# A change to a kernel

A Trainium2 kernel in Tile. Each change is traced through the code before it is run; then its result is given, and at the end why.

## The inputs

From the reference program:

~~~python
D_MODEL = 1024
BATCH = 1
SEQ = 256
DEPTH = 2
F32 = jnp.float32
GRID_W = 64
CTX_LEN = 256
EPS = 1e-6
LRU_WIDTH = D_MODEL // 2
LRU_BLOCKS = 8
LRU_BLOCK = LRU_WIDTH // LRU_BLOCKS
LRU_C = 8.0
CONV_W = 4
CONV_PAD = (2, 1)
GLA_HEADS = 4
GLA_DK = 64
GLA_DV = 128
GLA_KEY = GLA_HEADS * GLA_DK
GLA_VAL = GLA_HEADS * GLA_DV
GLA_RANK = 16
GLA_TAU = 16.0
GLA_CHUNK = 64
MIX_WIDTH = LRU_WIDTH + GLA_VAL
EVEN_SPLITS = (LRU_WIDTH, LRU_WIDTH, GLA_KEY, GLA_KEY, GLA_VAL, GLA_VAL, GLA_RANK, GLA_RANK)
EVEN_IN = sum(EVEN_SPLITS)
ATT_HEADS = 8
KV_HEADS = 2
Q_PER_KV = ATT_HEADS // KV_HEADS
HEAD_DIM = 128
ROPE_THETA = 10000.0
Q_BLOCK = 128
QKV_SPLITS = (ATT_HEADS * HEAD_DIM, KV_HEADS * HEAD_DIM, KV_HEADS * HEAD_DIM)
QKV_WIDTH = sum(QKV_SPLITS)
N_GROUPS = 4
EXPERTS_PER_GROUP = 4
N_EXPERTS = N_GROUPS * EXPERTS_PER_GROUP
EXPERT_HIDDEN = 512
TOP_K = 2
kernel_name = "hybrid_rglru_gla_gqa_hmoe_dit"
~~~

The reference program's inputs, by name, type and shape:

~~~text
x: float32 [1, 256, 1024]
c: float32 [1, 1024]
ctx: float32 [1, 256, 1024]
c_ctx: float32 [1024]
norm1: float32 [2, 1024]
norm2: float32 [2, 1024]
w_ada: float32 [2, 1024, 6144]
b_ada: float32 [2, 6144]
ev_w_in: float32 [1, 1024, 2592]
ev_conv_w: float32 [1, 4, 512]
ev_conv_b: float32 [1, 512]
ev_lru_wa: float32 [1, 2, 8, 64, 64]
ev_lru_ba: float32 [1, 2, 512]
ev_lru_wi: float32 [1, 2, 8, 64, 64]
ev_lru_bi: float32 [1, 2, 512]
ev_lru_lam: float32 [1, 2, 512]
ev_gla_wg: float32 [1, 2, 16, 256]
ev_gla_bg: float32 [1, 2, 256]
ev_gla_norm: float32 [1, 128]
ev_w_out: float32 [1, 1024, 1024]
od_w_qkv: float32 [1, 1024, 1536]
od_q_norm: float32 [1, 128]
od_k_norm: float32 [1, 128]
od_w_o: float32 [1, 1024, 1024]
moe_wg: float32 [2, 1024, 4]
moe_bg: float32 [2, 4]
moe_we: float32 [2, 1024, 16]
moe_be: float32 [2, 16]
moe_w1: float32 [2, 16, 1024, 512]
moe_w3: float32 [2, 16, 1024, 512]
moe_w2: float32 [2, 16, 512, 1024]
~~~

## The kernel

This version passes the check below. Parts that the changes do not touch are left out, as marked.

~~~python
from contextlib import ExitStack
import numpy as np
import concourse.bass as bass
import concourse.tile as tile
from concourse import mybir
from concourse._compat import with_exitstack
from concourse.masks import make_identity
F32 = mybir.dt.float32
F32R = mybir.dt.float32r
BF16 = mybir.dt.bfloat16
I32 = mybir.dt.int32
AF = mybir.ActivationFunctionType
# ... lines 13 to 16 left out
P = 128
D = 1024
KD = D // P
NTOK = 512
EPS = 1e-6
NE = 16
FAR = 16384.0
HEADS = 4
# ... lines 25 to 34 stand in the diff
    nc = tc.nc
    act, dve, pool, pe, sp = nc.scalar, nc.vector, nc.gpsimd, nc.tensor, nc.sync
    const = ctx.enter_context(tc.tile_pool(name="const", bufs=1))
    rt = ctx.enter_context(tc.tile_pool(name="rt", bufs=1))
    raw_p = ctx.enter_context(tc.tile_pool(name="raw", bufs=N_RAW))
    split_p = ctx.enter_context(tc.tile_pool(name="split", bufs=N_SPLIT))
    acc_p = ctx.enter_context(tc.tile_pool(name="acc", bufs=N_ACC, space=PSUM))
    aux_p = ctx.enter_context(tc.tile_pool(name="aux", bufs=3, space=PSUM))
    ada_p = ctx.enter_context(tc.tile_pool(name="ada", bufs=1, space=PSUM))
    dram = ctx.enter_context(tc.tile_pool(name="dram", bufs=1, space=DRAM))
# ... lines 45 to 48 left out
        return acc_p.tile([P, 512], F32, tag="acc", name="acc")
    def aux():
        return aux_p.tile([P, 512], F32, tag="aux", name="aux")
    order, where = [], {}
    slots = [(raw_p, "raw")] * N_RAW
    def plan(key, src):
        where[key] = len(order)
        order.append((key, src))
# ... lines 57 to 59 left out
    def ada_src(l, j, k):
        return I["w_ada"][l].rearrange("(p k) n -> p k n", k=KD)[:, k, j * 2048:(j + 1) * 2048]
    loaded = {}
    state = {"next": 0, "turn": 0}
    def feed(key):
        i = where[key]
        while state["next"] < min(len(order), i + len(slots)):
            k, src = order[state["next"]]
            pl, tag = slots[state["turn"] % len(slots)]
            r = pl.tile([P, 2048], F32, tag=tag, name="raw")
            sp.dma_start(r, src)
# ... lines 71 to 83 left out
    for b in range(2):
        for h in (1, 0):
            plan(("w_out", b, h), I["w_out"][b, :, h * 2048:(h + 1) * 2048])
            for _ in range(min(ADA_PER, len(ada_left))):
                plan(("ada", *ada_left[0]), ada_src(*ada_left.pop(0)))
    for a in ada_left:
        plan(("ada", *a), ada_src(*a))
    def w13(n, l, e, h):
        w = I[("w1", "w3")[n]][l, e].rearrange("(p k) n -> p (k n)", k=KD)
        plan((n, l, e, h), w[:, h * 2048:(h + 1) * 2048])
    def w2_(l, e, h):
        w = I["w2"][l, e].rearrange("(p k) n -> p (k n)", k=4)
# ... lines 96 to 104 left out
    for b in (2, 0, 1):
        plan_unit("w_qkv", I["w_qkv"], b)
    for b in range(2):
        plan_unit("w_o", I["w_o"], b)
# ... lines 109 to 115 left out
                w2_(1, e + o, h)
    ident = const.tile([P, P], F32, name="ident")
    make_identity(nc, ident)
    cv = const.tile([P, KD, 2], F32, name="cv")
    sp.dma_start(cv, I["cvec"])
    n1c = const.tile([P, 2, KD], F32, name="n1c")
# ... lines 122 to 136 stand in the diff
        v = const.tile([P, n], F32, tag="rs_v", name="rs_v", bufs=4)
        t = const.tile([P, n], F32, tag="rs_t", name="rs_t", bufs=4)
        dve.tensor_scalar(v, ssum, scale, EPS, op0=ALU.mult, op1=ALU.add)
        pool.tensor_tensor(dst, v, half_neg[:, 0:n], op=ALU.pow)
        dve.tensor_tensor(t, dst, dst, op=ALU.mult)
        dve.scalar_tensor_tensor(t, t, -0.5, v, op0=ALU.mult, op1=ALU.mult)
        dve.scalar_tensor_tensor(dst, t, 1.5, dst, op0=ALU.add, op1=ALU.mult)
    ada_ps = {}
    def ada_step(l, j, k):
        if k == 0:
            ada_ps["ps"] = ada_p.tile([P, 512], F32, tag="ada", name="ada")
# ... lines 148 to 154 stand in the diff
    ada_todo = [(l, j, k) for l in range(2) for j in range(3) for k in range(KD)]
    def ada_go(n):
        for _ in range(min(n, len(ada_todo))):
            ada_step(*ada_todo.pop(0))
    def ada_cols(l):
        ps = aux()
        for q in range(4):
            pe.transpose(ps[:, q * P:(q + 1) * P], mod[:, q * P:(q + 1) * P], ident)
        v = ps.rearrange("p (q c r) -> p q c r", q=4, c=4)
        r0 = 6 * l
        A1 = const.tile([P, KD, 2], F32, name=f"A1{l}")
        B1 = const.tile([P, KD, 2], F32, name=f"B1{l}")
        for h in range(2):
            n = n1c[:, l, 4 * h:4 * h + 4].unsqueeze(2).to_broadcast([P, 4, 2])
            dve.scalar_tensor_tensor(A1[:, 4 * h:4 * h + 4, :], v[:, :, 2 + h, r0:r0 + 2], 1.0, n,
# ... lines 170 to 185 stand in the diff
        dve.scalar_tensor_tensor(n2, mod, 1.0, n2, op0=ALU.add, op1=ALU.mult)
        return n2
    def split(src, on_act=True):
        hi = split_p.tile([P, 1024], F32R, tag="hi", name="whi")
        lo = split_p.tile([P, 1024], F32R, tag="lo", name="wlo")
        with tc.high_priority():
            if on_act:
                act.activation(hi, src, AF.Copy)
            else:
                dve.tensor_copy(hi, src)
            dve.tensor_tensor(lo, src, hi.bitcast(F32), op=ALU.subtract)
        return hi, lo
    def mm3(ps, a, b, first, last):
        pe.matmul(ps, a[0], b[0], start=first, stop=False)
        pe.matmul(ps, a[0], b[1], start=False, stop=False)
        pe.matmul(ps, a[1], b[0], start=False, stop=last)
    def unit_cols(name, b, hT, done, tokens_still, tiles=range(4), halves=(0, 1), after=None, on_act=True):
        hh, hl = hT
        pss = {m: acc() for m in tiles}
        for n, h in enumerate(halves):
            raw = feed((name, b, h))
            for q in range(2):
                wh, wl = split(raw[:, q * 1024:(q + 1) * 1024], on_act)
                for m in tiles:
                    for kk in range(2):
                        k = 4 * h + 2 * q + kk
                        first, last = n + q + kk == 0, n + q + kk == 3
                        tok = slice(m * P, (m + 1) * P)
                        if tokens_still:
                            w = [x[:, kk * 512:(kk + 1) * 512] for x in (wh, wl)]
                            mm3(pss[m], (hh[:, k, tok], hl[:, k, tok]), w, first, last)
                        else:
                            w = [x[:, kk * 512 + m * P:kk * 512 + (m + 1) * P] for x in (wh, wl)]
                            mm3(pss[m], w, (hh[:, k, :], hl[:, k, :]), first, last)
                    if n + q == 2:
                        done(m, pss[m])
# ... lines 222 to 228 stand in the diff
        hlo = hp.tile([P, KD, NTOK], F32R, tag="hlo", name="hlo")
        for t in range(4):
            jk = split_p.tile([P, D], F32R, tag="hi", name="jk")
            act.activation(jk, xres[:, t, :], AF.Square, accum_out=ss[:, t:t + 1])
            rsqrt(rs[:, t:t + 1], ss[:, t:t + 1], 1, 1.0 / D)
        xn = []
        for t in range(4):
            x = xres[:, t, :] if l == 0 else hp.tile([P, D], F32, tag="x4", name=f"xn{t}", bufs=4)
            dve.tensor_scalar(x, xres[:, t, :], rs[:, t:t + 1], None, op0=ALU.mult)
            xn.append(x)
        xts = []
        for k in range(KD):
# ... lines 241 to 247 stand in the diff
            ada_go(KD)
        A1, B1 = ada_cols(l)
        for k, xt in enumerate(xts):
            for i, sl in ((1, slice(0, 256)), (0, slice(256, 512))):
                dve.tensor_scalar(xt[:, sl], xt[:, sl], A1[:, k, i:i + 1], B1[:, k, i:i + 1],
                                  op0=ALU.mult, op1=ALU.add)
            act.activation(hhi[:, k, :], xt, AF.Copy)
            dve.tensor_tensor(hlo[:, k, :], xt, hhi[:, k, :].bitcast(F32), op=ALU.subtract)
        return hhi, hlo
# ... lines 257 to 263 left out
    def load_router():
        sp.dma_start(rwt, I["rw"])
        sp.dma_start(rbt, I["rb"])
        sp.dma_start(summer, I["summer"])
        sp.dma_start(pri, I["pri"])
        sp.dma_start(iota, I["iota"])
        sp.dma_start(tid, I["tid"])
        pool.memset(tri, 1.0)
        pool.affine_select(tri[:, 0, :], tri[:, 0, :], pattern=[[1, P]], compare_op=ALU.is_gt, fill=0.0,
                           base=0, channel_multiplier=-1)
    h2d = {l: dram.tile([(4, 2)[l] * P, D], F32, name=f"h2d{l}") for l in range(2)}
# ... lines 275 to 281 stand in the diff
            return rt.tile([P, NT, *shape], F32, tag=name, name=name)
        n2 = scale2(tmp, l)
        A2, B2 = {}, {}
        pl = aux()
# ... lines 286 to 293 stand in the diff
            x = xres[:, t0 + t, :]
            ss, rs = (rt.tile([P, 1], F32, tag=f"r2{n}{t}", name="r2") for n in range(2))
            jk = split_p.tile([P, D], F32R, tag="hi", name="jk")
            act.activation(jk, x, AF.Square, accum_out=ss)
            rsqrt(rs, ss, 1, 1.0 / D)
            h2 = h2_of(t)
            R.h2.append(h2)
            hv = h2.rearrange("q (k p) -> q p k", k=KD)
            for n in range(2):
                a = tmp("xa2")
                dve.scalar_tensor_tensor(a, x[:, n * 512:(n + 1) * 512], rs, A2[i][n], op0=ALU.mult, op1=ALU.mult)
                dve.tensor_tensor(hv[:, n * 64:(n + 1) * 64, :], a.rearrange("q (p k) -> q p k", k=KD),
                                  B2[i][n].rearrange("q (p k) -> q p k", k=KD), op=ALU.add)
            if l == 0:
                sp.dma_start(h2d[l][t * P:(t + 1) * P, :], h2)
            for hf in range(2):
                ps = aux()
                for kk in range(4):
                    k = 4 * hf + kk
                    pe.transpose(ps[:, kk * P:(kk + 1) * P], h2[:, k * P:(k + 1) * P], ident)
                hT = tmp("h2T")
                act.activation(hT, ps, AF.Copy)
                for kk in range(4):
                    pe.matmul(pl[32 * kk:32 * kk + 32, t * P:(t + 1) * P], rwt[:, l, 4 * hf + kk, :],
                              hT[:, kk * P:(kk + 1) * P], start=(hf == 0), stop=(hf == 1))
        ls = tmp("ls")
        act.activation(ls[:, 0:NTK], pl[:, 0:NTK], AF.Copy)
        pt = aux()
        for t in range(NT):
            pe.matmul(pt[:, t * 32:(t + 1) * 32], ls[:, t * P:(t + 1) * P], summer, start=True, stop=True)
        lg = st("lg", 20)
        dve.tensor_tensor(lg, pt[:, 0:NT * 32].rearrange("p (t e) -> p t e", t=NT)[:, :, 0:20],
                          rbt[:, l:l + 1, :].to_broadcast([P, NT, 20]), op=ALU.add)
        pri3 = pri.unsqueeze(1).to_broadcast([P, NT, 4])
# ... lines 328 to 346 left out
        e2 = st("e2", 4)
# ... lines 348 to 374 left out
        R.cnt = rt.tile([P, 1], I32, tag="cnti", name="cnti")
        dve.tensor_reduce(cnt, pp[:, 64:64 + NE], axis=AX.X, op=ALU.max)
        dve.tensor_copy(R.cnt, cnt)
        def prepare():
# ... lines 379 to 381 left out
            for k in range(2):
# ... lines 383 to 385 left out
                row = rt.tile([P, NT], F32, tag=f"dst{k}", name=f"dst{k}")
# ... lines 387 to 406 left out
        R.M, R.pos, R.wq, R.prepare, R.tables = M, pos, wq, prepare, tables
# ... lines 408 to 417 left out
    def spare(l, wk, d4, e, jx, jw):
# ... lines 419 to 427 left out
        for hf in range(2):
            ps = aux()
            for kk in range(4):
                k = 4 * hf + kk
                pe.transpose(ps[:, kk * P:(kk + 1) * P], xg[:, k * P:(k + 1) * P], ident)
            act.activation(xT[:, hf * 512:(hf + 1) * 512], ps, AF.Copy)
        he = wk.tile([P, 4, P], F32, tag="he", name="hev")
        for m in range(4):
            ps = aux()
            for n, w in enumerate((I["w1"], I["w3"])):
                wt = d4("wv")
                src = w[l, bass.ds(e, 1)].rearrange("o (p k) n -> (o p) k n", k=KD)
                sp.dma_start(wt.rearrange("p (k n) -> p k n", k=KD), src[:, :, m * P:(m + 1) * P])
# ... lines 441 to 443 left out
            sl = wk.tile([P, 512], F32, tag="sl", name="slv")
            act.activation(sl[:, 0:P], ps[:, 0:P], AF.Silu)
            dve.tensor_tensor(he[:, m, :], sl[:, 0:P], ps[:, P:2 * P], op=ALU.mult)
        ps = aux()
        for k in range(4):
            pe.transpose(ps[:, k * P:(k + 1) * P], he[:, k, :], ident)
        hT = wk.tile([P, 512], F32, tag="sl", name="hTv")
        act.activation(hT, ps, AF.Copy)
        y = d4("yv")
        for m in range(4):
            wt = d4("wv")
            src = I["w2"][l, bass.ds(e, 1)].rearrange("o (k p) n -> (o p) k n", p=P)
            sp.dma_start(wt.rearrange("p (k n) -> p k n", k=4), src[:, :, m * 256:(m + 1) * 256])
            ps = aux()
            for k in range(4):
                pe.matmul(ps[:, 0:256], hT[:, k * P:(k + 1) * P], wt[:, k * 256:(k + 1) * 256],
                          start=(k == 0), stop=(k == 3))
            act.activation(y[:, m * 256:(m + 1) * 256], ps[:, 0:256], AF.Copy, scale=cw)
        scatter(l, ci[:, 1:2], y)
    for t in range(4):
        src = I["ctx"] if t < 2 else I["x"]
        sp.dma_start(xres[:, t, :], src[(t % 2) * P:(t % 2 + 1) * P, :])
# ... lines 466 to 481 stand in the diff
    sp4, nsp4, e_, w_, w2s, s_ = (const.tile([P, 4, 2], F32, name=f"lam{n}") for n in range(6))
    act.activation(e_, lam, AF.Abs)
    act.activation(e_, e_, AF.Exp, scale=-1.0)
    dve.tensor_scalar(w_, e_, 2.0, None, op0=ALU.add)
    dve.reciprocal(w_, w_)
# ... lines 487 to 489 left out
    for n in (13, 11, 9, 7, 5, 3, 1):
        dve.tensor_tensor(s_, s_, w2s, op=ALU.mult)
        dve.tensor_scalar(s_, s_, 1.0 / n, None, op0=ALU.add)
    dve.tensor_tensor(s_, s_, w_, op=ALU.mult)
    dve.tensor_scalar(w_, lam, -1.0, 0.0, op0=ALU.mult, op1=ALU.max)
# ... lines 495 to 545 stand in the diff
    gnb = const.tile([P, P], F32, name="gnb")
    sp.dma_start(gnb, I["gnb"])
    msk = const.tile([P, 2, P], I32, name="msk")
# ... lines 549 to 564 stand in the diff
            k = 2 * c + kk
            hf = tmp("hf")
            dve.tensor_tensor(hf, hT[0][:, k, :].bitcast(F32), hT[1][:, k, :].bitcast(F32), op=ALU.add)
# ... lines 568 to 623 stand in the diff
                row = slice(pr * CH, (pr + 1) * CH)
# ... lines 625 to 655 stand in the diff
            at = {}
            for d in range(2):
                a = tmp("at")
                pool.memset(a, 0.0)
                ps = aux()
                for ti in range(2):
# ... lines 662 to 668 stand in the diff
                at[d] = a
            ps = aux()
            for ti in range(2):
                t = 2 * tpr + ti
# ... lines 673 to 708 stand in the diff
        dve.tensor_scalar(x2, x2, 0.044715, 1.0, op0=ALU.mult, op1=ALU.add)
# ... lines 710 to 732 stand in the diff
            sl = slice(n * 512, (n + 1) * 512)
            dve.tensor_tensor(y, ps, g1[int(t < 2)][n], op=ALU.mult)
            dve.tensor_tensor(xres[:, t, sl], xres[:, t, sl], y, op=ALU.add)
        unit_cols("w_out", n, (mhi, mlo), add_res, True, halves=(1, 0),
                  after=lambda n=n: ada_go(ADA_PER if n == 0 else 0))
    for t in range(4):
        D_(f"x1{t}", xres[:, t, :])
# ... lines 740 to 748 stand in the diff
    pa.close()
    pm = ExitStack()
    wk = pm.enter_context(tc.tile_pool(name="wk", bufs=2))
    def d4(name):
        return wk.tile([P, D], F32, tag="d4", name=name, bufs=5)
    rv = nc.values_load(R.cnt[0:1, 0:1], min_val=0, max_val=NTOK)
    with tc.If(rv > P):
        for base in range(P, NTOK, P):
            jx, jw = R.tables(base, "tv", d4)
# ... lines 758 to 760 left out
    def prep_x(e):
# ... lines 762 to 767 left out
        for hf in range(2):
            ps = aux()
            for kk in range(4):
                k = 4 * hf + kk
                pe.transpose(ps[:, kk * P:(kk + 1) * P], xg[:, k * P:(k + 1) * P], ident)
            a, b = (x[:, 4 * hf:4 * hf + 4, :].rearrange("p k n -> p (k n)") for x in (xh, xl))
            act.activation(a, ps, AF.Copy)
            dve.tensor_tensor(b, ps, a.bitcast(F32), op=ALU.subtract)
# ... lines 776 to 779 left out
        raw = feed((n, 0, e, h))
# ... lines 781 to 790 left out
    for e in range(NE):
        hidden(e, 0, 1)
        sl = wk.tile([P, 512], F32, tag="sl", name="sl")
# ... lines 794 to 799 left out
        ps = aux()
# ... lines 801 to 805 left out
        dve.tensor_tensor(hl, ps, hh.bitcast(F32), op=ALU.subtract)
        if e + 1 < NE:
            hidden(e + 1, 0, 0)
        py = [acc(), acc()]
        for h in range(2):
            raw = feed((2, 0, e, h))
            for q in range(2):
                wh, wl = split(raw[:, q * 1024:(q + 1) * 1024])
                k = 2 * h + q
                ks = slice(k * P, (k + 1) * P)
                for n in range(2):
                    ws = slice(n * 512, (n + 1) * 512)
# ... lines 818 to 821 left out
        for n in range(2):
            act.activation(y[:, n * 512:(n + 1) * 512], py[n], AF.Copy, scale=wgt[:, e:e + 1])
        scatter(0, ix[:, NE + e:NE + e + 1], y)
    def rowt(name):
        return wk.tile([P, 512], F32, tag="g2", name=name, bufs=5)
    g2 = [rows(rowt, i, 2, mod, 2) for i in range(2)]
    def add_moe(l, d4, t, NT, g2):
        ya, yb = d4("ya"), d4("yb")
        for k, y in ((0, ya), (1, yb)):
            act.dma_start(y, yd[l][(k * NT + t) * P:(k * NT + t + 1) * P, :])
        dve.tensor_tensor(ya, ya, yb, op=ALU.add)
        for n in range(2):
            sl = slice(n * 512, (n + 1) * 512)
            x = xres[:, 4 - NT + t, sl]
            dve.tensor_tensor(ya[:, sl], ya[:, sl], g2[n], op=ALU.mult)
            dve.tensor_tensor(x, x, ya[:, sl], op=ALU.add)
    for t in range(4):
        add_moe(0, d4, t, 4, g2[int(t < 2)])
    pm.close()
    for t in range(4):
        D_(f"x2{t}", xres[:, t, :])
    pb = ExitStack()
    hp1 = pb.enter_context(tc.tile_pool(name="hp1", bufs=1))
# ... lines 845 to 855 stand in the diff
        jk = hp1.tile([P, P], F32, tag="jk", name="jk", bufs=2)
        y = tmp1("hy")
        for h in range(n):
            act.activation(jk, raw[:, h * P:(h + 1) * P], AF.Square, accum_out=hs_[:, h:h + 1])
        rsqrt(rs, hs_, n, 1.0 / P)
        for h in range(n):
            sl = slice(h * P, (h + 1) * P)
            dve.scalar_tensor_tensor(y[:, sl].rearrange("p (two j) -> p j two", two=2),
                                     raw[:, sl].rearrange("p (j two) -> p j two", two=2), rs[:, h:h + 1],
# ... lines 865 to 868 left out
        z, a, b = tmp1("hz"), tmp1("ha"), tmp1("hb")
        y4, z4, a4, b4 = (x[:, 0:n * P].rearrange("p (h two j) -> p h two j", h=n, two=2) for x in (y, z, a, b))
        co, si = (rope[:, t - 2, k:k + 1, :].to_broadcast([P, n, 64]) for k in range(2))
# ... lines 872 to 876 left out
        dve.tensor_tensor(z4[:, :, 0, :], a4[:, :, 0, :], b4[:, :, 0, :], op=ALU.subtract)
        dve.tensor_tensor(z4[:, :, 1, :], a4[:, :, 1, :], b4[:, :, 1, :], op=ALU.add)
        return z
    kT = [tmp1(f"kT{g}") for g in range(2)]
    vv = {}
    def take_kv(t, ps):
        r = tmp1("kv")
        act.activation(r, ps, AF.Copy)
        vv[t] = r[:, 256:512]
        z = heads(r, 1, 2, t)
        pt = aux()
        for g in range(2):
            pe.transpose(pt[:, g * P:(g + 1) * P], z[:, g * P:(g + 1) * P], ident)
# ... lines 890 to 907 left out
    olo = hp1.tile([P, KD, 256], F32R, tag="hlo", name="olo")
    SC = float(P) ** -0.5
    for h in range(8):
        b, g = h // 4, h // 4
        pT = {}
        for t in (2, 3):
            ps = acc()
            pe.matmul(ps, qT[b, t][:, (h % 4) * P:(h % 4 + 1) * P], kT[g], start=True, stop=True)
            mx = hp1.tile([P, 1], F32, tag="mx", name="mx", bufs=4)
            sm = hp1.tile([P, 1], F32, tag="sm", name="sm", bufs=4)
            dve.tensor_reduce(mx, ps, axis=AX.X, op=ALU.max)
            dve.tensor_scalar(mx, mx, -SC, None, op0=ALU.mult)
            p = tmp1("p")
            act.activation(p, ps, AF.Exp, scale=SC, bias=mx, accum_out=sm)
            dve.reciprocal(sm, sm)
            dve.tensor_scalar(p, p, sm, None, op0=ALU.mult)
            pt = aux()
            for k in range(4):
                pe.transpose(pt[:, k * P:(k + 1) * P], p[:, k * P:(k + 1) * P], ident)
            for k in range(2):
                if t == 2:
                    pT[k] = tmp1("pT")
                dst = pT[k].rearrange("p (k n) -> p k n", k=2)[:, :, (t - 2) * P:(t - 1) * P]
                act.activation(dst, pt[:, k * 256:(k + 1) * 256].rearrange("p (k n) -> p k n", k=2), AF.Copy)
# ... lines 932 to 935 left out
        act.activation(ohi[:, h, :], po[:, 0:256], AF.Copy)
        dve.tensor_tensor(olo[:, h, :], po[:, 0:256], ohi[:, h, :].bitcast(F32), op=ALU.subtract)
    g1 = rows(tmp1, 0, 4, mod, 0)
    for n in range(2):
        def add_res1(t, ps, n=n):
            y = tmp1("y")
            x = xres[:, 2 + t, n * 512:(n + 1) * 512]
# ... lines 943 to 949 stand in the diff
    HC = P // 2
    def d4b(name):
        return wk.tile([P, D], F32, tag="d4", name=name, bufs=5)
    def rowt1(name):
        return wk.tile([P, 512], F32, tag="g2", name=name, bufs=3)
    g2 = rows(rowt1, 0, 5, mod, 2)
    rv = nc.values_load(R.cnt[0:1, 0:1], min_val=0, max_val=2 * P)
    with tc.If(rv > HC):
# ... lines 958 to 961 left out
        for t in range(2):
            pool.dma_start(h2d[1][t * P:(t + 1) * P, :], R.h2[t])
        R.prepare()
        for base in range(HC, 2 * P, P):
            jx, jw = R.tables(base, "tv", d4b)
# ... lines 967 to 974 left out
    dve.tensor_tensor(mt, R.M[0], R.M[1], op=ALU.add)
    dve.scalar_tensor_tensor(pm_, R.pos, 1.0, mt, op0=ALU.add, op1=ALU.mult)
    dve.tensor_scalar(pm_, pm_, -1.0, None, op0=ALU.add)
    OH, CT = [], {}
    for t in range(2):
        oh = wk.tile([P, NE, HC], F32, name=f"OH{t}", bufs=1)
        dve.tensor_tensor(oh, iota[:, 0:HC].unsqueeze(1).to_broadcast([P, NE, HC]),
                          pm_[:, t, :].unsqueeze(2).to_broadcast([P, NE, HC]), op=ALU.is_equal)
        OH.append(oh)
    for k in range(2):
        dst = wt if k == 0 else tw
        dve.tensor_tensor(dst, R.M[k], R.wq[k].to_broadcast([P, 2, NE]), op=ALU.mult)
# ... lines 987 to 991 left out
            ps = ada_p.tile([P, 512], F32, tag="ada", name="gat")
# ... lines 993 to 1011 left out
    for p in range(NE // 2):
# ... lines 1013 to 1021 left out
        sl = wk.tile([P, 512], F32, tag="sl", name="sl")
# ... lines 1023 to 1026 left out
        ps = ada_p.tile([P, 512], F32, tag="ada", name="heT")
        for k in range(4):
            pe.transpose(ps[:, k * P:(k + 1) * P], he[:, k, :], ident)
        hT_ = wk.tile([P, 512], F32, tag="hT", name="hT")
        act.activation(hT_, ps, AF.Copy)
        ps = ada_p.tile([P, 512], F32, tag="ada", name="cT")
        for t in range(2):
            pe.transpose(ps[:, t * P:(t + 1) * P], OW[t][:, 2 * p:2 * p + 2, :].rearrange("p e s -> p (e s)"), ident)
        ct_ = wk.tile([P, 256], F32, tag="ct", name="ct")
        act.activation(ct_, ps[:, 0:256], AF.Copy)
        py = [aux(), aux()]
# ... lines 1038 to 1051 left out
    for t in range(2):
        for n in range(2):
            sl = slice(n * 512, (n + 1) * 512)
            y = wk.tile([P, 512], F32, tag="sl", name="yo")
# ... lines 1056 to 1061 left out
def _layout(i):
# ... lines 1063 to 1068 left out
    n2 = np.zeros((2, P, 512), np.float32)
    ba = np.zeros((P, 512), np.float32)
    for c in range(4):
        for s in range(2):
            for l in range(2):
                if c < 2:
                    n2[l, 32 * c + 2 * (3 * l + 2) + s] = i["norm2"][l, c * 512:(c + 1) * 512]
                for j in range(3):
                    ba[32 * c + 2 * (3 * l + j) + s] = i["b_ada"].reshape(2, 3, 4, 512)[l, j, c]
    f["n2rows"] = n2
    f["bada"] = ba
    def units(w, cols):
        w = w.reshape(KD, P, -1).transpose(1, 0, 2)
        return np.stack([w[:, :, c:c + 512].reshape(P, KD * 512) for c in cols])
    w = i["ev_w_in"][0]
    f["w_in"] = units(w, (0, 1024, 1536, 2048, 512))
    f["w_lr"] = w.reshape(KD, P, -1).transpose(1, 0, 2)[:, :, 2560:2592]
# ... lines 1086 to 1091 left out
    f["rope"] = np.stack([np.cos(ang), np.sin(ang)], 1).astype(np.float32).reshape(2, P, 2, 64).transpose(1, 0, 2, 3)
    qk = np.concatenate([i["od_q_norm"], i["od_k_norm"]])
    f["qkn"] = np.broadcast_to(qk[None], (P, 2, P))
    pc = np.zeros((P, 4, 12), np.float32)
    rows = [*i["ev_conv_w"][0], i["ev_conv_b"][0], *i["ev_lru_ba"][0], *i["ev_lru_bi"][0], *i["ev_lru_lam"][0]]
    for n, r in enumerate(rows):
        pc[:, :, n] = r.reshape(4, P).T
    f["pcol"] = pc
    f["gbc"] = i["ev_gla_bg"][0].reshape(2, 2, P).transpose(2, 0, 1)
    wg = np.zeros((P, 2, 256), np.float32)
    for c in range(4):
        for d in range(2):
            wg[32 * c + 16 * d:32 * c + 16 * d + 16, d] = i["ev_gla_wg"][0, d]
    f["wg4"] = wg.reshape(P, 512)
    f["gnb"] = np.broadcast_to(i["ev_gla_norm"][0], (P, P))
    bd = np.zeros((2, 2, P, 4, P), np.float32)
    for g, nm in enumerate(("ev_lru_wa", "ev_lru_wi")):
# ... lines 1109 to 1115 stand in the diff
    rw = np.zeros((2, P, KD, 32), np.float32)
    rw[..., 0:4] = i["moe_wg"].reshape(2, P, KD, 4)
    rw[..., 4:20] = i["moe_we"].reshape(2, P, KD, NE)
    f["rw"] = rw.transpose(1, 0, 2, 3)
    rb = np.concatenate([i["moe_bg"], i["moe_be"]], axis=1)
    f["rb"] = np.broadcast_to(rb[None], (P, 2, 20))
# ... lines 1122 to 1140 left out
~~~

## The check

Each version is built for the chip and then run in the instruction-level simulator with its race detector on. The run must end, and the outputs must be finite and agree with the reference within bounds. A version can fail by a data race, a semaphore race, a deadlock, NaN or inf, wrong values, a read of memory that it has not written, or a refusal by the build. The simulator fills memory that was never written with NaN and refuses most reads of bytes that still belong to an earlier tile. Tile gives a tile its slot at its first write; tiles of one tag take their slots in the order in which the code first writes them, while other ready work may be reordered; a deadlock over slots is found when the kernel is built.

## Change 1, to the kernel above

~~~diff
--- before.py
+++ after.py
@@ -25,10 +25,11 @@
 CH = 64
 GELU_C = 0.7978845608028654
 ADA_PER = 3
-N_TMP0 = 27
+N_TMP0 = 7
+N_WIDE = 8
 N_TMP1 = 22
 N_ACC = 4
-N_RAW = 5
+N_RAW = 4
 N_SPLIT = 4
 @with_exitstack
 def backbone(ctx, tc, I, out, dbg=None):
@@ -122,15 +123,13 @@
     sp.dma_start(n1c, I["n1c"])
     mod = const.tile([P, 512], F32, name="mod")
     sp.dma_start(mod, I["bada"])
-    cT = const.tile([P, 6, KD, 32], F32, name="cT")
+    cT = const.tile([P, KD, 42], F32, name="cT")
     pool.memset(cT, 0.0)
     ce = const.tile([P, KD, 2], F32, name="ce")
     act.activation(ce, cv, AF.Exp, scale=-1.0)
     dve.tensor_scalar(ce, ce, 1.0, None, op0=ALU.add)
     dve.reciprocal(ce, ce)
-    dve.tensor_tensor(ce, cv, ce, op=ALU.mult)
-    for b in range(6):
-        pool.tensor_copy(cT[:, b, :, 2 * b:2 * b + 2], ce)
+    dve.tensor_tensor(cT[:, :, 10:12], cv, ce, op=ALU.mult)
     half_neg = const.tile([P, 16], F32, name="half_neg")
     pool.memset(half_neg, -0.5)
     def rsqrt(dst, ssum, n, scale):
@@ -148,7 +147,7 @@
         ps, b = ada_ps["ps"], 3 * l + j
         r = feed(("ada", l, j, k))
         for c in range(4):
-            pe.matmul(ps[32 * c:32 * c + 32, :], cT[:, b, k, :], r[:, c * 512:(c + 1) * 512],
+            pe.matmul(ps[32 * c:32 * c + 32, :], cT[:, k, 10 - 2 * b:42 - 2 * b], r[:, c * 512:(c + 1) * 512],
                       start=(k == 0), stop=(k == KD - 1))
         if k == KD - 1:
             dve.tensor_tensor(mod, ps, mod, op=ALU.add)
@@ -170,16 +169,24 @@
                                      op0=ALU.add, op1=ALU.mult)
             dve.tensor_copy(B1[:, 4 * h:4 * h + 4, :], v[:, :, h, r0:r0 + 2])
         return A1, B1
-    def rows(alloc, i, b, m, c):
+    def rows(alloc, i, b, m, c, row_alloc=None):
         t = alloc("modc")
         pool.dma_start(t.rearrange("(c r) n -> c r n", r=32)[c:c + 2, 0, :],
                        m.rearrange("(c r) n -> c r n", r=32)[c:c + 2, 2 * b + i, :])
         out_ = []
         for h in range(2):
-            r = alloc("row")
+            r = (row_alloc or alloc)("row")
             pool.partition_broadcast(r, t[32 * (c + h):32 * (c + h) + 1, :])
             out_.append(r)
         return out_
+    def carve(wide):
+        left = []
+        def take(name):
+            if not left:
+                w = wide(name)
+                left.extend(w[:, m, :] for m in range(4))
+            return left.pop(0)
+        return take
     def scale2(alloc, l):
         n2 = alloc("n2")
         sp.dma_start(n2, I["n2rows"][l])
@@ -222,7 +229,7 @@
             if after:
                 after()
     xres = const.tile([P, 4, D], F32, name="xres")
-    def norm_T(l, hp, tmp):
+    def norm_T(l, hp, wide):
         ss = const.tile([P, 4], F32, name=f"ss1{l}")
         rs = const.tile([P, 4], F32, name=f"rs1{l}")
         hhi = hp.tile([P, KD, NTOK], F32R, tag="hhi", name="hhi")
@@ -241,7 +248,9 @@
             ps = aux()
             for t in range(4):
                 pe.transpose(ps[:, t * P:(t + 1) * P], xn[t][:, k * P:(k + 1) * P], ident)
-            xt = tmp("xt")
+            if k % 4 == 0:
+                xw = wide("xw")
+            xt = xw[:, k % 4, :]
             act.activation(xt, ps, AF.Copy)
             xts.append(xt)
         if l == 0:
@@ -275,7 +284,7 @@
     yd = {l: dram.tile([2 * (4, 2)[l] * P, D], F32, name=f"yd{l}") for l in range(2)}
     class Route:
         pass
-    def route(l, NT, hp, tmp, stream, h2_of):
+    def route(l, NT, wide, tmp, stream, h2_of):
         R = Route()
         t0, NTK = 4 - NT, NT * P
         def st(name, *shape):
@@ -286,8 +295,9 @@
         for t in range(NT):
             i = stream(t)
             if i not in A2:
-                A2[i] = rows(tmp, i, 3 * l + 2, n2, 0)
-                B2[i] = rows(tmp, i, 3 * l + 1, mod, 2)
+                cut = carve(wide)
+                A2[i] = rows(tmp, i, 3 * l + 2, n2, 0, cut)
+                B2[i] = rows(tmp, i, 3 * l + 1, mod, 2, cut)
         R.h2 = []
         for t in range(NT):
             i = stream(t)
@@ -466,16 +476,16 @@
     pa = ExitStack()
     hp = pa.enter_context(tc.tile_pool(name="hp", bufs=1))
     tp = pa.enter_context(tc.tile_pool(name="tp", bufs=N_TMP0))
+    wp = pa.enter_context(tc.tile_pool(name="wp", bufs=N_WIDE))
     def tmp(name="t"):
         return tp.tile([P, 512], F32, tag="t", name=name)
-    hT = norm_T(0, hp, tmp)
+    def wide(name="w"):
+        return wp.tile([P, 2072], F32, tag="w", name=name)[:, 0:2048].rearrange("p (m n) -> p m n", m=4)
+    hT = norm_T(0, hp, wide)
     pcol = const.tile([P, 4, 12], F32, name="pcol")
     sp.dma_start(pcol, I["pcol"])
-    bd = {}
-    for d in range(2):
-        for g in range(2):
-            bd[g, d] = tmp(f"bd{g}{d}")
-            sp.dma_start(bd[g, d], I["bd"][g, d])
+    bd = wide("bd")
+    sp.dma_start(bd, I["bd"])
     hb = const.tile([P, 4, 4], F32, name="hb")
     dve.tensor_scalar(hb, pcol[:, :, 5:9], 0.5, None, op0=ALU.mult)
     lam = pcol[:, :, 9:11]
@@ -495,51 +505,47 @@
     dve.scalar_tensor_tensor(s_, s_, 2.0, w_, op0=ALU.mult, op1=ALU.add)
     dve.tensor_scalar(sp4, s_, 4.0, None, op0=ALU.mult)
     dve.tensor_scalar(nsp4, s_, -4.0, None, op0=ALU.mult)
-    u, hsum = {}, {}
-    xa = hp.tile([P, 4, 518], F32, tag="xa", name="xa")
+    xa = wp.tile([P, 4, 518], F32, tag="w", name="xa")
     for o in (0, 1, 258, 259, 260, 517):
         pool.memset(xa[:, :, o:o + 1], 0.0)
+    u = wide("u")
     def take_xa(m, ps):
         v = xa[:, m, :].rearrange("p (s n) -> p s n", s=2)
         act.activation(v[:, :, 2:258], ps.rearrange("p (s n) -> p s n", s=2), AF.Copy)
-        um = tmp(f"u{m}")
-        u3 = um.rearrange("p (s n) -> p s n", s=2)
+        u3 = u[:, m, :].rearrange("p (s n) -> p s n", s=2)
         dve.tensor_scalar(u3, v[:, :, 0:256], pcol[:, m, 0:1], pcol[:, m, 4:5], op0=ALU.mult, op1=ALU.add)
         for j in range(1, 4):
             dve.scalar_tensor_tensor(u3, v[:, :, j:j + 256], pcol[:, m, j:j + 1], u3,
                                      op0=ALU.mult, op1=ALU.add)
-        u[m] = um
+    hsum = {}
     def lru(d):
-        A, B, Q = {}, {}, {}
+        th, a, b, q = (wide(n) for n in ("th", "a", "b", "q"))
         for m in range(4):
             blk = slice(m * P, (m + 1) * P)
             pr, pi = aux(), aux()
-            pe.matmul(pr, bd[0, d][:, blk], u[m], start=True, stop=True)
-            pe.matmul(pi, bd[1, d][:, blk], u[m], start=True, stop=True)
-            th, a, b, q = tmp("th"), tmp("a"), tmp("b"), tmp("q")
-            act.activation(th, pr, AF.Tanh, scale=0.5, bias=hb[:, m, d:d + 1])
-            act.activation(b, pi, AF.Tanh, scale=0.5, bias=hb[:, m, 2 + d:3 + d])
-            act.activation(a, th, AF.Exp, scale=nsp4[:, m, d:d + 1], bias=nsp4[:, m, d:d + 1])
-            act.activation(th, th, AF.Tanh, scale=sp4[:, m, d:d + 1], bias=sp4[:, m, d:d + 1])
-            dve.scalar_tensor_tensor(b, b, 1.0, u[m], op0=ALU.add, op1=ALU.mult)
-            pool.tensor_tensor(q, a, a, op=ALU.mult)
-            dve.scalar_tensor_tensor(q, q, 1.0, th, op0=ALU.add, op1=ALU.mult)
-            A[m], B[m], Q[m] = a, b, q
+            pe.matmul(pr, bd[:, 2 * d, blk], u[:, m, :], start=True, stop=True)
+            pe.matmul(pi, bd[:, 2 * d + 1, blk], u[:, m, :], start=True, stop=True)
+            act.activation(th[:, m, :], pr, AF.Tanh, scale=0.5, bias=hb[:, m, d:d + 1])
+            act.activation(b[:, m, :], pi, AF.Tanh, scale=0.5, bias=hb[:, m, 2 + d:3 + d])
+            act.activation(a[:, m, :], th[:, m, :], AF.Exp, scale=nsp4[:, m, d:d + 1], bias=nsp4[:, m, d:d + 1])
+            act.activation(th[:, m, :], th[:, m, :], AF.Tanh, scale=sp4[:, m, d:d + 1], bias=sp4[:, m, d:d + 1])
+            dve.scalar_tensor_tensor(b[:, m, :], b[:, m, :], 1.0, u[:, m, :], op0=ALU.add, op1=ALU.mult)
+            pool.tensor_tensor(q[:, m, :], a[:, m, :], a[:, m, :], op=ALU.mult)
+            dve.scalar_tensor_tensor(q[:, m, :], q[:, m, :], 1.0, th[:, m, :], op0=ALU.add, op1=ALU.mult)
+        act.activation(q, q, AF.Sqrt, scale=0.25)
         for m in range(4):
-            act.activation(Q[m], Q[m], AF.Sqrt, scale=0.25)
-        for m in range(4):
-            a, b = A[m], B[m]
-            pool.tensor_tensor(b, b, Q[m], op=ALU.mult)
-            h = tmp("h")
+            h, am, bm = th[:, m, :], a[:, m, :], b[:, m, :]
+            (pool if m % 2 else dve).tensor_tensor(bm, bm, q[:, m, :], op=ALU.mult)
             if d == 0:
-                dve.tensor_tensor_scan(h, a, b, 0.0, op0=ALU.mult, op1=ALU.add)
-                hsum[m] = h
+                dve.tensor_tensor_scan(h, am, bm, 0.0, op0=ALU.mult, op1=ALU.add)
             else:
                 for s, init in ((0, 0.0), (256, h[:, 0:1])):
                     sl = slice(s, s + 256)
-                    dve.tensor_tensor_scan(h[:, sl][:, ::-1], a[:, sl][:, ::-1], b[:, sl][:, ::-1],
+                    dve.tensor_tensor_scan(h[:, sl][:, ::-1], am[:, sl][:, ::-1], bm[:, sl][:, ::-1],
                                            init, op0=ALU.mult, op1=ALU.add)
-                pool.tensor_tensor(hsum[m], hsum[m], h, op=ALU.add)
+                pool.tensor_tensor(hsum[0][:, m, :], hsum[0][:, m, :], h, op=ALU.add)
+        if d == 0:
+            hsum[0] = th
     unit_cols("w_in", 0, hT, take_xa, False)
     gbc = const.tile([P, 2, 2], F32, name="gbc")
     sp.dma_start(gbc, I["gbc"])
@@ -549,16 +555,15 @@
     sp.dma_start(msk, I["gmask"])
     wlr = hp.tile([P, KD, 32], F32, name="wlr")
     sp.dma_start(wlr, I["w_lr"])
+    wg4 = tmp("wg4")
+    sp.dma_start(wg4, I["wg4"])
     lru(0)
-    qk = {}
+    qk = wide("qk")
     def take_qk(m, ps):
-        qk[m] = tmp(f"qk{m}")
         with tc.high_priority():
-            act.activation(qk[m], ps, AF.Copy)
+            act.activation(qk[:, m, :], ps, AF.Copy)
     unit_cols("w_in", 1, hT, take_qk, False, after=lambda: ada_go(ADA_PER))
     lru(1)
-    wg4 = tmp("wg4")
-    sp.dma_start(wg4, I["wg4"])
     plr = aux()
     for kk in range(2):
         for c in range(4):
@@ -568,56 +573,57 @@
             pe.matmul(plr[32 * c:32 * c + 32, :], wlr[:, k, :], hf, start=(kk == 0), stop=(kk == 1))
     lrp = tmp("lrp")
     act.activation(lrp, plr, AF.Copy)
-    v_ = {}
+    az, mz = wide("az"), wide("mz")
+    for n in range(4):
+        d, ct = n // 2, n % 2
+        pz = aux()
+        pe.matmul(pz, wg4[:, n * P:(n + 1) * P], lrp, start=True, stop=True)
+        bias = gbc[:, d, ct:ct + 1]
+        act.activation(az[:, n, :], pz, AF.Abs, bias=bias)
+        dve.tensor_scalar(mz[:, n, :], pz, bias, 0.0, op0=ALU.add, op1=ALU.min)
+    act.activation(az, az, AF.Exp, scale=-1.0)
+    act.activation(az, az, AF.Ln, bias=1.0)
+    smk = []
+    for d in range(2):
+        smk.append(tmp("smk"))
+        pool.memset(smk[d], 1.0)
+        pool.memset(smk[d].rearrange("p (c i) -> p c i", i=CH)[:, :, (0, CH - 1)[d]:(1, CH)[d]], 0.0)
+    for n in range(4):
+        r = slice(None) if n < 2 else slice(None, None, -1)
+        dve.tensor_tensor(mz[:, n, :], mz[:, n, :], az[:, n, :], op=ALU.subtract)
+        dve.tensor_tensor_scan(az[:, n, r], smk[n // 2][:, r], mz[:, n, r], 0.0, op0=ALU.mult, op1=ALU.add)
+    g = az
+    qg, kg, kd = wide("qg"), wide("kg"), mz
+    dec = const.tile([P, 4, 8], F32, name="dec")
+    for d in range(2):
+        dd = slice(2 * d, 2 * d + 2)
+        g4 = g[:, dd, :].rearrange("p n (c i) -> p (n c) i", i=CH)
+        last = g4[:, :, CH - 1:CH] if d == 0 else g4[:, :, 0:1]
+        dve.tensor_tensor(kd[:, dd, :].rearrange("p n (c i) -> p (n c) i", i=CH), g4,
+                          last.to_broadcast([P, 16, CH]), op=ALU.subtract)
+        act.activation(kd[:, dd, :], kd[:, dd, :], AF.Exp, scale=-1.0 / 16)
+        act.activation(dec[:, dd, :], last.rearrange("p (n c) o -> p n (c o)", n=2), AF.Exp, scale=1.0 / 16)
+        dve.tensor_tensor(kd[:, dd, :], kd[:, dd, :], qk[:, 2:4, :], op=ALU.mult)
+        act.activation(kg[:, dd, :], g[:, dd, :], AF.Exp, scale=-1.0 / 16)
+        pool.tensor_tensor(kg[:, dd, :], kg[:, dd, :], qk[:, 2:4, :], op=ALU.mult)
+        act.activation(qg[:, dd, :], g[:, dd, :], AF.Exp, scale=1.0 / 16)
+        dve.scalar_tensor_tensor(qg[:, dd, :], qg[:, dd, :], 0.125, qk[:, 0:2, :], op0=ALU.mult, op1=ALU.mult)
+    vt = wide("v")
     def take_v(m, ps):
-        v_[m] = tmp(f"v{m}")
         with tc.high_priority():
-            act.activation(v_[m], ps, AF.Copy)
+            act.activation(vt[:, m, :], ps, AF.Copy)
     unit_cols("w_in", 2, hT, take_v, True, after=lambda: ada_go(ADA_PER))
-    g_, qg, kg, kdT, dec = {}, {}, {}, {}, {}
-    for d in range(2):
-        smk = tmp("smk")
-        pool.memset(smk, 1.0)
-        pool.memset(smk.rearrange("p (c i) -> p c i", i=CH)[:, :, (0, CH - 1)[d]:(1, CH)[d]], 0.0)
-        for ct in range(2):
-            pz = aux()
-            pe.matmul(pz, wg4[:, d * 256 + ct * P:d * 256 + (ct + 1) * P], lrp, start=True, stop=True)
-            az, mz = tmp("az"), tmp("mz")
-            bias = gbc[:, d, ct:ct + 1]
-            act.activation(az, pz, AF.Abs, bias=bias)
-            dve.tensor_scalar(mz, pz, bias, 0.0, op0=ALU.add, op1=ALU.min)
-            act.activation(az, az, AF.Exp, scale=-1.0)
-            act.activation(az, az, AF.Ln, bias=1.0)
-            pool.tensor_tensor(mz, mz, az, op=ALU.subtract)
-            r = slice(None) if d == 0 else slice(None, None, -1)
-            dve.tensor_tensor_scan(az[:, r], smk[:, r], mz[:, r], 0.0, op0=ALU.mult, op1=ALU.add)
-            g_[d, ct] = az
-    for d in range(2):
-        for ct in range(2):
-            g = g_[d, ct]
-            g3 = g.rearrange("p (c i) -> p c i", i=CH)
-            last = g3[:, :, CH - 1:CH] if d == 0 else g3[:, :, 0:1]
-            e1, e2, e3 = tmp("qg"), tmp("kg"), tmp("kd")
-            dve.tensor_tensor(e3.rearrange("p (c i) -> p c i", i=CH), g3,
-                              last.to_broadcast([P, 8, CH]), op=ALU.subtract)
-            act.activation(e3, e3, AF.Exp, scale=-1.0 / 16)
-            pool.tensor_tensor(e3, e3, qk[2 + ct], op=ALU.mult)
-            dc = const.tile([P, 8], F32, name=f"dec{d}{ct}")
-            act.activation(dc, last.rearrange("p c o -> p (c o)"), AF.Exp, scale=1.0 / 16)
-            act.activation(e1, g, AF.Exp, scale=1.0 / 16)
-            dve.scalar_tensor_tensor(e1, e1, 0.125, qk[ct], op0=ALU.mult, op1=ALU.mult)
-            act.activation(e2, g, AF.Exp, scale=-1.0 / 16)
-            dve.tensor_tensor(e2, e2, qk[2 + ct], op=ALU.mult)
-            ps = aux()
-            for t in range(4):
-                pe.transpose(ps[:, t * P:(t + 1) * P], e3[:, t * P:(t + 1) * P], ident)
-            kt = tmp("kdT")
-            act.activation(kt, ps, AF.Copy)
-            qg[d, ct], kg[d, ct], kdT[d, ct], dec[d, ct] = e1, e2, kt, dc
+    kdT = wide("kdT")
+    for n in range(4):
+        ps = aux()
+        for t in range(4):
+            pe.transpose(ps[:, t * P:(t + 1) * P], kd[:, n, t * P:(t + 1) * P], ident)
+        act.activation(kdT[:, n, :], ps, AF.Copy)
     S = {}
     for d in range(2):
         seq = list(range(8)) if d == 0 else [3, 2, 1, 0, 7, 6, 5, 4]
         for ct in range(2):
+            n4 = 2 * d + ct
             dsb = [aux(), aux()]
             for c in seq[:-1]:
                 pr, t = c % 2, c // 2
@@ -625,31 +631,30 @@
                 for hp_ in range(2):
                     h = 2 * ct + hp_
                     pe.matmul(dsb[pr][hp_ * CH:(hp_ + 1) * CH, t * P:(t + 1) * P],
-                              kdT[d, ct][row, t * P + hp_ * CH:t * P + (hp_ + 1) * CH],
-                              v_[t][row, h * P:(h + 1) * P], start=True, stop=True)
-            st = xres[:, 2 * d + ct, :].rearrange("p (c e) -> p c e", c=8)
+                              kdT[row, n4, t * P + hp_ * CH:t * P + (hp_ + 1) * CH],
+                              vt[row, t, h * P:(h + 1) * P], start=True, stop=True)
+            st = xres[:, n4, :].rearrange("p (c e) -> p c e", c=8)
             for n, c in enumerate(seq[:-1]):
                 nx = seq[n + 1]
                 ds = dsb[c % 2][:, (c // 2) * P:(c // 2 + 1) * P]
                 if n == 0:
                     dve.tensor_copy(st[:, nx, :], ds)
                 else:
-                    dve.scalar_tensor_tensor(st[:, nx, :], st[:, c, :], dec[d, ct][:, c:c + 1], ds,
+                    dve.scalar_tensor_tensor(st[:, nx, :], st[:, c, :], dec[:, n4, c:c + 1], ds,
                                              op0=ALU.mult, op1=ALU.add)
             S[d, ct] = st
-    sg = {}
+    sg = wide("sg")
     def take_r(m, ps):
-        th = tmp("rth")
+        th = sg[:, m, :]
         act.activation(th, ps, AF.Tanh, scale=0.5)
         dve.scalar_tensor_tensor(th, th, 1.0, ps, op0=ALU.add, op1=ALU.mult)
         th3 = th.rearrange("p (h e) -> p h e", h=4)
         dve.scalar_tensor_tensor(th3, th3, 0.5, gnb.unsqueeze(1).to_broadcast([P, 4, P]),
                                  op0=ALU.mult, op1=ALU.mult)
-        sg[m] = th
     unit_cols("w_in", 3, hT, take_r, True, after=lambda: ada_go(ADA_PER))
     oss = const.tile([P, 16], F32, name="oss")
     ors = const.tile([P, 16], F32, name="ors")
-    osb = {}
+    ob = wide("ob")
     for tpr in range(2):
         for pr in range(2):
             row = slice(pr * CH, (pr + 1) * CH)
@@ -662,7 +667,7 @@
                     tok = slice((2 * tpr + ti) * P, (2 * tpr + ti + 1) * P)
                     for ct in range(2):
                         pe.matmul(ps[:, (2 * ti + ct) * P:(2 * ti + ct + 1) * P],
-                                  kg[d, ct][row, tok], qg[d, ct][row, tok], start=True, stop=True)
+                                  kg[row, 2 * d + ct, tok], qg[row, 2 * d + ct, tok], start=True, stop=True)
                 dve.copy_predicated(a.rearrange("p (n i) -> p n i", n=4),
                                     msk[:, d:d + 1, :].to_broadcast([P, 4, P]),
                                     ps.rearrange("p (n i) -> p n i", n=4))
@@ -673,36 +678,35 @@
                 for ct in range(2):
                     h = 2 * ct + pr
                     reg = slice((2 * ti + ct) * P, (2 * ti + ct + 1) * P)
-                    ops = [(ps[:, reg], at[d][:, reg], v_[t][:, h * P:(h + 1) * P], False) for d in range(2)]
+                    ops = [(ps[:, reg], at[d][:, reg], vt[:, t, h * P:(h + 1) * P], False) for d in range(2)]
                     for cp in range(2):
                         c = 2 * t + cp
                         dirs = [d for d in range(2) if c != (0, 3)[d]]
                         for d in dirs:
-                            ops.append((ps[cp * CH:(cp + 1) * CH, reg], qg[d, ct][row, c * CH:(c + 1) * CH],
+                            ops.append((ps[cp * CH:(cp + 1) * CH, reg], qg[row, 2 * d + ct, c * CH:(c + 1) * CH],
                                         S[d, ct][row, c, :], d == dirs[-1]))
                     for n, (o, l, r, last) in enumerate(ops):
                         pe.matmul(o, l, r, start=(n == 0), stop=last)
-            o, jk = tmp("o"), tmp("jk")
+            o, jk = ob[:, 2 * tpr + pr, :], tmp("jk")
             act.activation(o, ps, AF.Copy)
             for ti in range(2):
                 for ct in range(2):
                     reg = slice((2 * ti + ct) * P, (2 * ti + ct + 1) * P)
                     n = (2 * tpr + ti) * 4 + 2 * ct + pr
                     act.activation(jk[:, 0:P], o[:, reg], AF.Square, accum_out=oss[:, n:n + 1])
-            osb[tpr, pr] = o
     rsqrt(ors, oss, 16, 1.0 / P)
     mhi = hp.tile([P, KD, NTOK], F32R, tag="hhi", name="mhi")
     mlo = hp.tile([P, KD, NTOK], F32R, tag="hlo", name="mlo")
-    yb = {}
+    yb = sg
     for t in range(4):
-        yb[t] = tmp(f"yb{t}")
         for h in range(4):
             n = 4 * t + h
             ct, pr = h // 2, h % 2
             reg = slice((2 * (t % 2) + ct) * P, (2 * (t % 2) + ct + 1) * P)
-            dve.scalar_tensor_tensor(yb[t][:, h * P:(h + 1) * P], osb[t // 2, pr][:, reg], ors[:, n:n + 1],
-                                     sg[t][:, h * P:(h + 1) * P], op0=ALU.mult, op1=ALU.mult)
-    ya = {}
+            hs_ = slice(h * P, (h + 1) * P)
+            dve.scalar_tensor_tensor(yb[:, t, hs_], ob[:, 2 * (t // 2) + pr, reg], ors[:, n:n + 1],
+                                     sg[:, t, hs_], op0=ALU.mult, op1=ALU.mult)
+    ya = hsum[0]
     def take_ga(m, ps):
         x2, x3 = tmp("ga2"), tmp("ga3")
         act.activation(x2, ps, AF.Square)
@@ -710,23 +714,23 @@
         dve.tensor_tensor(x3, x2, ps, op=ALU.mult)
         act.activation(x3, x3, AF.Tanh, scale=GELU_C)
         dve.scalar_tensor_tensor(x3, x3, 1.0, ps, op0=ALU.add, op1=ALU.mult)
-        dve.scalar_tensor_tensor(x3, x3, 0.5, hsum[m], op0=ALU.mult, op1=ALU.mult)
-        ya[m] = x3
+        dve.scalar_tensor_tensor(ya[:, m, :], x3, 0.5, ya[:, m, :], op0=ALU.mult, op1=ALU.mult)
     unit_cols("w_in", 4, hT, take_ga, False, after=lambda: ada_go(ADA_PER))
     for b in range(4):
         ps = aux()
         for t in range(4):
-            pe.transpose(ps[:, t * P:(t + 1) * P], yb[t][:, b * P:(b + 1) * P], ident)
+            pe.transpose(ps[:, t * P:(t + 1) * P], yb[:, t, b * P:(b + 1) * P], ident)
         act.activation(mhi[:, 4 + b, :], ps, AF.Copy)
         dve.tensor_tensor(mlo[:, 4 + b, :], ps, mhi[:, 4 + b, :].bitcast(F32), op=ALU.subtract)
     for m in range(4):
-        act.activation(mhi[:, m, :], ya[m], AF.Copy)
-        dve.tensor_tensor(mlo[:, m, :], ya[m], mhi[:, m, :].bitcast(F32), op=ALU.subtract)
+        act.activation(mhi[:, m, :], ya[:, m, :], AF.Copy)
+        dve.tensor_tensor(mlo[:, m, :], ya[:, m, :], mhi[:, m, :].bitcast(F32), op=ALU.subtract)
     load_router()
     for t in range(4):
         src = I["ctx"] if t < 2 else I["x"]
         pool.dma_start(xres[:, t, :], src[(t % 2) * P:(t % 2 + 1) * P, :])
-    g1 = [rows(tmp, i, 1, mod, 0) for i in range(2)]
+    cut = carve(wide)
+    g1 = [rows(tmp, i, 1, mod, 0, cut) for i in range(2)]
     for n in range(2):
         def add_res(t, ps, n=n):
             y = tmp("y")
@@ -740,9 +744,9 @@
     h2x = {}
     def h2_of(t):
         if t % 2 == 0:
-            h2x[t // 2] = hp.tile([P, 2, D], F32, tag="xa", name="h2x")
+            h2x[t // 2] = wide("h2x").rearrange("p m n -> p (m n)").rearrange("p (t d) -> p t d", t=2)
         return h2x[t // 2][:, t % 2, :]
-    R = route(0, 4, hp, tmp, lambda t: int(t < 2), h2_of)
+    R = route(0, 4, wide, tmp, lambda t: int(t < 2), h2_of)
     R.prepare()
     ix, wgt = R.tables(0, "t0", tmp)
     ada_go(100)
@@ -845,11 +849,13 @@
     tp1 = pb.enter_context(tc.tile_pool(name="tp1", bufs=N_TMP1))
     def tmp1(name="t"):
         return tp1.tile([P, 512], F32, tag="t", name=name)
+    def wide1(name):
+        return hp1.tile([P, 4, 512], F32, tag="xw", name=name, bufs=2)
     rope = hp1.tile([P, 2, 2, 64], F32, name="rope")
     pool.dma_start(rope, I["rope"])
     qkn = hp1.tile([P, 2, P], F32, name="qkn")
     pool.dma_start(qkn, I["qkn"])
-    hT = norm_T(1, hp1, tmp1)
+    hT = norm_T(1, hp1, wide1)
     def heads(raw, w, n, t):
         hs_ = hp1.tile([P, n], F32, tag="hs", name="hs", bufs=4)
         rs = hp1.tile([P, n], F32, tag="hr", name="hr", bufs=4)
@@ -943,7 +949,7 @@
             dve.tensor_tensor(y, ps, g1[n], op=ALU.mult)
             dve.tensor_tensor(x, x, y, op=ALU.add)
         unit_cols("w_o", n, (ohi, olo), add_res1, True, (0, 1))
-    R = route(1, 2, hp1, tmp1, lambda t: 0, lambda t: xres[:, t, :])
+    R = route(1, 2, wide1, tmp1, lambda t: 0, lambda t: xres[:, t, :])
     pb.close()
     pm = ExitStack()
     wk = pm.enter_context(tc.tile_pool(name="wk1", bufs=2))
@@ -1109,7 +1115,7 @@
         for n in range(8):
             r = 64 * (n % 2)
             bd[g, :, r:r + 64, n // 2, r:r + 64] = i[nm][0, :, n]
-    f["bd"] = bd.reshape(2, 2, P, 512)
+    f["bd"] = bd.reshape(2, 2, P, 512).transpose(2, 1, 0, 3).reshape(P, 4, 512)
     j, q = np.arange(P)[:, None], np.arange(P)[None, :]
     same = j // CH == q // CH
     f["gmask"] = np.stack([same & (j <= q), same & (j >= q)], axis=1).astype(np.int32)
~~~

### Trace

1. Hunks in order.
   - Constants: N_TMP0 27 to 7, N_WIDE=8 added, N_RAW 5 to 4.
   - `cT` becomes `[P, KD, 42]`, and the ada matmul uses a sliding 32-column window of it.
   - `rows` gains `row_alloc`; `carve` is added.
   - `norm_T` puts its eight `xt` into two wide tiles.
   - `route` takes `wide` in place of `hp`.
   - Pool `wp`, tag "w", holds `bd`, `xa`, `u`, the `lru` temporaries, `qk`, `az`, `mz`, `kg`, `qg`, `vt`, `kdT`, `sg`, `ob`, the row tiles and `h2x`.
   - The gate chain moves ahead of `unit_cols("w_in", 2, ...)`, and `wg4` loads earlier.
   - The second phase gets `wide1`, tag "xw", bufs=2.
   - Host side: `f["bd"]` is transposed.

2. `cT` window. The product of `cv` and `ce` stands at columns 10:12 of 42, with zeros elsewhere from `pool.memset(cT, 0.0)`. For b=0 the window is 10:42, so the product lands at column 0. For b=3 it is 4:36 and lands at 6. For b=5 it is 0:32 and lands at 10. That is 2b each time, as `2 * b:2 * b + 2` placed it. The memset and the DVE write overlap in one tile, so Tile orders them.

3. `bd` indexing. The host array is (g, d, P, 512). `transpose(2, 1, 0, 3)` gives (P, d, g, 512), flattened to index 2d+g. The reads `bd[:, 2 * d, blk]` and `bd[:, 2 * d + 1, blk]` are g=0 and g=1. This matches `bd[0,d]` and `bd[1,d]`.

4. Do eight "w" slots suffice? First writes in code order:
   - xw0, xw1, bd, xa, u, then th0, a0, b0, q0. The ninth tile, q0, needs one release. Both xw tiles are last read at the `hhi`/`hlo` writes inside `norm_T`, which depend on nothing later.
   - xa ends in `take_xa`, before `lru(0)`. Then qk arrives with bd, u and th0 kept; a0, b0 and q0 end with `lru(0)`.
   - `lru(1)`: bd, u, th0, qk, th1, a1, b1, q1 make exactly 8. No other wide tile is written before this group ends.

5. The later part of the same list. After `lru(1)`, th0 (as `hsum[0]`) and qk live. Then az, mz, kg, qg, vt and kdT are added, again 8, with `kd` sharing mz. The six needed slots come from bd, u, th1, a1, b1 and q1, all last read in `lru(1)`. `sg` takes one freed by qk or az, both finished when qg is computed. Live at `ob`: th0, qg, kg, vt, sg, ob, with kdT finished at the `S` matmuls. The rows then need one tile for g1 (4 rows) and one per stream in `route` (A2 two rows, B2 two), plus two `h2x`; sg, ob, qg, kg and vt are finished by then. No cycle arises, because every required release depends only on earlier code.

6. Does the 7-slot "t" tag starve? wg4, the transient `hf` and lrp overlap as at most a few. After that come two `smk`, two `at` and a `jk`. `take_ga` holds two. `rows` holds one `modc` per call, and n2 lives beside it. `xa2`, `h2T` and `ls` are short. The inside of `R.tables` is left out, but it also runs on `d4` with bufs=5, a pool which carries other tiles too, so its demand there fits in five.

7. `lru` values. `h` is `th[:, m, :]`, written by the scan after q has absorbed th and the whole-tile Sqrt has run. For d=1, m=0 the second scan takes `h[:, 0:1]`, written by the first; both go through tracked tile accesses. `hsum[0]` is set to th0 after d=0 and summed in place for d=1. The Pool multiplies for odd m and DVE multiplies for even m touch only SBUF, so the no-PSUM rule for GpSimd is respected.

8. Gate chain. n = 2d+ct, so `wg4[:, n * P:...]` equals d*256+ct*128. For n=0 the scan runs forward with smk[0], for n=3 reversed with smk[1]. The subtraction reads az before the scan overwrites it. `g4` merges n stride 512 with c stride 64: 8·64 = 512, legal. `kd` overwrites mz only after the scan has read it. `dec` is `[P, 4, 8]`, read at `dec[:, n4, c:c + 1]`. The factors 0.125 and ±1/16 are as before.

9. Could the moved `take_v`, under high priority, be first written ahead of kg? First writes of one tag keep code order, so vt follows qg. PSUM demand is unchanged: four acc for the unit, aux one or two at a time.

10. In-place reuse. `yb = sg`: each `hs_` block reads and writes the same elements once. `ya = hsum[0]`: x3 times ya into ya at the same indices. `ob[:, 2 * (t // 2) + pr, reg]` matches the write index 2·tpr+pr. `mhi` takes tag "hhi" only after the last `unit_cols` reads of `hT`, as before.

11. `xa` is 4·518 = 2072 elements, the same 8288 bytes as a wide tile. Its six border columns are memset and the copy fills 2:258 of each half, so the conv taps j..j+256 read only written bytes. `h2x` reshapes 4·512 into 2·1024, contiguous.

12. N_RAW=4. `feed` loads up to item i+3, which finds a free slot once the items up to i-1 are released; in the `unit_cols` calls for `w_in` their reads are already coded. The prefetch limit follows `len(slots)`, so pool and lookahead shrink together.

13. Second phase. `wide1` gives two xw tiles, enough for eight `xt`. `route` with one stream takes a third after those are finished.

14. Space. First phase: wide +66304, tmp −40960, raw −8192, xa −8288, cT −4800, a net of about +4064 bytes. Second phase: +16384 −8192 −4800 = +3392. The printed large pools (raw, split, hp, wp, tp) come to about 180000 bytes against about 212992 usable, leaving about 33000 for `const` and `rt`. The `const` tiles that are shown come to about 24 KB, led by xres at 16384; the router and `rt` tiles are largely left out, so the total cannot be formed. This stays open as the main risk.

15. Weighing. No printed line gives a wrong index, an unwritten read or an unordered access. The riskiest new access is `lru(1)` filling all eight slots, closed because a0, b0 and q0 are last read in `lru(0)`. The remaining doubt is SBUF space, then unseen uses of the 7-slot tag. The forecast is that the version passes.

Verdict before the run: it passes the check (chance of passing: 75 in 100).

### Result

The version passed the check.

## Why change 1 passed

A near version deadlocked:

~~~text
DeadlockException: Deadlock detected!
Tile b_1001 (needed by I-1008, InstActivation from kernel.py::529) is waiting for a slot of tag 'w' of pool 'wp' (bufs=8); all of that tag's slots are held by bd_318, kdT_974, kg_793, qg_792, th_512, th_999, u_361, v_811.
Tile aux_1036 (needed by I-1038, InstMatmult from kernel.py::526) is waiting for a slot of tag 'aux' (without tag= or offset=, a tile's tag is its name) of pool 'aux' (bufs=3); all of that tag's slots are held by aux_1004, aux_1015, aux_1026.
[cut]
~~~

From that version to this one:

~~~diff
--- before.py
+++ after.py
@@ -564,4 +564,5 @@
             act.activation(qk[:, m, :], ps, AF.Copy)
     unit_cols("w_in", 1, hT, take_qk, False, after=lambda: ada_go(ADA_PER))
+    lru(1)
     plr = aux()
     for kk in range(2):
@@ -619,5 +620,4 @@
             pe.transpose(ps[:, t * P:(t + 1) * P], kd[:, n, t * P:(t + 1) * P], ident)
         act.activation(kdT[:, n, :], ps, AF.Copy)
-    lru(1)
     S = {}
     for d in range(2):
~~~

The narrowest place is `lru(1)`, which needs four fresh tiles (`th`, `b`, `a`, `q`) while it still reads `bd` and `u`. Tag "w" has `N_WIDE = 8`.

In the passing version `lru(1)` directly follows `unit_cols("w_in", 1, ...)`. Then `bd`, `u`, the first `th` (kept as `hsum[0]`) and `qk` are alive, and the four new tiles make exactly eight. `bd`, `u` and the second `th`, `a`, `b`, `q` end there, giving the six slots for `az`, `mz`, `kg`, `qg`, `vt` and `kdT`.

The near version called `lru(1)` after `kdT`. The message lists the holders: `bd_318`, `u_361`, `th_512`, `kg_793`, `qg_792`, `v_811`, `kdT_974`, plus the new `th_999`. `b_1001` is the ninth. `bd`, `u` and `th_999` are freed only by work of `lru(1)` that comes after `b`; the other five have readers further down the code. The matmuls that read `kdT`, `v`, `kg` and `qg` first need an `aux` slot, and those are all held too, so nothing can be released. The three held `aux` tiles are likely a consequence: the `pi` inputs of the activations that write `b`.

The deciding rule comes from the check's terms and the message: slots are given at first write, in code order within a tag, and `bufs` must cover the new tile and everything whose last reader cannot run until that tile has its slot. The cycle is found while building, so no program reaches a chip.

The trace in hindsight. The forecast was right, and step 4 decided it: bd, u, th0 and qk plus four new tiles fill exactly eight slots, and step 5 names the six slots released afterwards.

One detail in step 4 is false: "th0, a0, b0, q0" as first writes in code order. The code writes `th`, then `b`, then `a`, then `q`. The ninth tile is still `q`, so the count stands.

Step 6 infers the demand of `R.tables` from `d4`'s five buffers although its body is left out. Step 14 recounts correctly (66304 − 40960 − 8192 − 8288 − 4800 = 4064; 16384 − 8192 − 4800 = 3392) but left the space total open. The pass settles that SBUF suffices and that seven "t" slots do not deadlock.

To carry over. When per-block tiles are merged into a few wide tiles of one tag, count the live tiles at each call in first-write order, including inputs that a later call still reads: moving one call can turn exactly full into a cycle.
